# A change to a kernel

A Trainium2 kernel in raw Bass. Each change is traced through the code before it is run; then its result is given, and at the end why.

## The inputs

From the reference program:

~~~python
D_MODEL = 1024
BATCH = 1
SEQ = 512
DEPTH = 1
N_ATTN_HEADS = 8
HEAD_DIM = 64
ATTN_WIDTH = N_ATTN_HEADS * HEAD_DIM
N_CONV_GROUPS = 8
CONV_GROUP_DIM = 64
CONV_WIDTH = N_CONV_GROUPS * CONV_GROUP_DIM
CONV_KSIZE = 3
D_FF = 2816
Q_BLOCK = 128
N_SUBLAYERS = 3
N_MOD = 3
EPS = 1e-6
FFN_RES_WEIGHT = 0.5
MIX_IN_WIDTH = 3 * CONV_WIDTH + 3 * ATTN_WIDTH + 2 * D_MODEL
CHUNK = 64
PLE_DIM = 256
GMLP_GROUPS = 8
GMLP_GROUP_DIM = 128
GMLP_WIDTH = GMLP_GROUPS * GMLP_GROUP_DIM
GMLP_BLOCK = 128
FOX_HEADS = 16
FOX_HEAD_DIM = 64
FOX_WIDTH = FOX_HEADS * FOX_HEAD_DIM
CONV_WIDTH_2 = 3
N_BRANCH = 2
IN_COLS = 2 * GMLP_WIDTH + 3 * FOX_WIDTH + FOX_HEADS + N_BRANCH * D_MODEL
_drawn_inputs = setup_inputs
def setup_inputs(seed=0):
    out = dict(first_inputs(seed))
    for name, value in second_inputs(seed + 1).items():
        if name != "x":
            out[name + "_2"] = value
    return out
def setup_inputs(seed=0):
    import zlib
    import numpy as np
    out = dict(_drawn_inputs(seed))
    spreads = {}
    factors = {'norm1_g': 8.0,
     'norm2_g': 6.278,
     'b_merge': 8.0,
     'norm3_g': 45.82,
     'norm_mix_g_2': 4.313,
     'gmlp_ln_g_2': 8.0,
     'gmlp_ln_b_2': 8.0,
     'norm_ffn_g_2': 12.215,
     'conv_b_2': 12.459,
     'norm_ple_g_2': 200.0,
     'norm_final_g_2': 22.534,
     'gmlp_b_s_2': 3.014,
     'p_2': 8.0,
     'w_ple_2': 8.0,
     'w_ple_gate_2': 8.0}
    for name, (base, spread) in spreads.items():
        noise = np.random.default_rng([zlib.crc32(name.encode()), seed]).standard_normal(out[name].shape)
        drawn = base * np.exp(spread * noise) if base else spread * noise
        out[name] = __import__('jax').numpy.asarray(drawn.astype(out[name].dtype))
    for name, factor in factors.items():
        out[name] = (out[name] * factor).astype(out[name].dtype)
    return out
~~~

## The kernel

This version passes the check below. Parts that the changes do not touch are left out, as marked.

~~~python
from contextlib import ExitStack
import concourse.bass as bass
from concourse import mybir
F32 = mybir.dt.float32
F32R = mybir.dt.float32r
ACT = mybir.ActivationFunctionType
ALU = mybir.AluOpType
AX_X = mybir.AxisListType.X
P = 128
S = 512
D = 1024
DT = D // P
DFF = 2816
FT = DFF // P
ST = S // P
HD = 64
# ... lines 17 to 20 left out
Q_SCALE = HD ** -0.5
RING = 4
LEAD = 3
SLOT = 8 * P
FFN_PARTS = [(0, 12, (6, 6)), (12, 10, (5, 5))]
Q_OFF = {3: 0, 2: 512, 0: 896, 1: 1024}
K_OFF = {0: 0, 1: 512, 3: 896, 2: 1024}
PACK = 1280
T_PARTS = [((0,), 0, 512), ((1, 3), 512, 512), ((2,), 1024, 256)]
B_DENSE, B_S, B_T, B_O = 0, 1, 4, 7
def plan():
    at, n = {}, 0
# ... lines 33 to 36 left out
        at[name] = n
# ... lines 38 to 46 left out
def build(nc, a, out):
# ... lines 48 to 50 left out
    with ctx:
        base_addr = 16512
        cursor = [base_addr]
        def place(name, shape, dt, offset=None):
            size = 4
            for x in shape[1:]:
                size *= x
            at = cursor[0] if offset is None else offset
            if offset is None:
                cursor[0] += (size + 31) // 32 * 32
            t = nc.alloc_sbuf_tensor_at(name, shape, dt, offset=at)
            return t
# ... lines 63 to 73 left out
        ones_r = place("ones_r", [P, P], F32R)
# ... lines 75 to 83 left out
        tmp = place("tmp", [P, 2 * S], F32)
        sq = place("sq", [P, 2 * S], F32)
        ssq = place("ssq", [P, S], F32)
        late = cursor[0]
# ... lines 88 to 91 left out
        row = 4 * S
        def rows(n):
            return region + n * row
# ... lines 95 to 97 left out
        ada_at = end - 8 * row
        ada_acc = place("ada_acc", [P, 2 * D], F32, ada_at)
        ada_ring = place("ada_ring", [P, 4 * S], F32, ada_at + 4 * row)
        ah = place("ah", [P, 12 * S], F32R, rows(0))
        al = place("al", [P, 12 * S], F32R, rows(12))
        prod = place("prod", [P, 2 * S], F32, rows(24))
        assert rows(32) <= ada_at
# ... lines 105 to 112 stand in the diff
            t["pr"] = place(tag + "pr", [P, 2 * PACK], F32, at_pr)
            return t, at
        o1h = place("o1h", [P, AT * S], F32R, rows(0))
        o1l = place("o1l", [P, AT * S], F32R, rows(4))
        cb1 = place("cb1", [P, AT * S], F32, rows(8))
        t1, at = attention_tiles("a1_", rows(17), rows(12))
        t1["x"] = place("x1", [P, 2 * PACK], F32, at)
        assert at + 8 * PACK <= ada_at
        t1["oh"], t1["ol"] = o1h, o1l
# ... lines 122 to 128 left out
        m2h = place("m2h", [P, DT * S], F32R, late)
# ... lines 130 to 133 left out
        t2, at = attention_tiles("a2_", rows(30), rows(8))
        assert at <= end
        t2["oh"], t2["ol"] = o2h, o2l
        bnst = place("bnst", [P, ST * 8 * 6], F32, rows(13))
        bnmv = place("bnmv", [P, ST * 2], F32, rows(13) + 768)
        rstd = place("rstd", [P, ST], F32, rows(13) + 832)
# ... lines 140 to 146 stand in the diff
        gvh = place("gvh", [P, S], F32R, rows(8))
        gvl = place("gvl", [P, S], F32R, rows(9))
        gwh = place("gwh", [P, 2 * P], F32R, rows(10))
        gwl = place("gwl", [P, 2 * P], F32R, rows(10) + 1024)
        gsm = [place(f"gsm{x}", [P, 4 * P], F32, at) for x, at in enumerate((rows(11), rows(12), late, late + row))]
        ptok = place("ptok", [P, ST * 256], F32, rows(0))
        pxh = place("pxh", [P, 2 * S], F32R, rows(2))
# ... lines 154 to 162 stand in the diff
        def tile(t, m, w=S):
# ... lines 164 to 172 stand in the diff
        C_CW0, C_CW1, C_NMIX, C_NFFN, C_NPLE, C_FIN = P, P + 44, P + 88, P + 96, P + 104, P + 112
        C_CW2, C_CB, C_KW = 2 * P, 2 * P + 44, 2 * P + 88
        VROWS = (120, 120, 100)
# ... lines 176 to 201 left out
        mods_done = sem("mods_done")
        derived = sem("derived")
        def stage_sems(tag, names):
# ... lines 205 to 212 stand in the diff
        G = stage_sems("gmlp", "stat aggr sd rinv ld0 ld1 ld2 ld3 mask0 mask w_tr w_hi w_lo n1 n2 n3 v_hi v_lo mix z bs a a_hi a_lo")
        PL = stage_sems("ple", "ld tr hi lo sg t h")
        FN = stage_sems("final", "ld tr sq sum rms inv y")
        zeroed = sem("zeroed")
# ... lines 217 to 226 left out
        CREDITS_PE = ahead(RING, chunk_done) + ahead(1, A["att1"]["av"], A["att2"]["av"], G["mix"])
        CREDITS_ACT = ahead(2, F["gate"], F["hi"], CV["c"], G["z"], PL["sg"]) \
            + ahead(1, MG["sa"], MG["sb"], A["att1"]["p"], A["att2"]["s_free"])
        CREDITS_DVE = ahead(RING, w_lo) + ahead(8, F["step"]) \
# ... lines 231 to 237 stand in the diff
        def _(sp):
            def load(c, it, src):
                r, kt = c % RING, src.shape[1]
                dst = raw[:, r * SLOT:r * SLOT + kt * P].rearrange("p (k n) -> p k n", n=P)
                sp.wait_ge(w_lo, c + 1 + it)
                sp.sem_inc(slots_taken, 1)
                sp.dma_start(dst, src).then_inc(raw_ld[r], 16)
# ... lines 245 to 247 left out
            def load_ffn(f, w_gu, w_down):
                for (j0, tiles, kts), (gb, db) in zip(FFN_PARTS, chunks[f]):
                    with sp.Fori(0, tiles // 2) as i:
# ... lines 251 to 329 left out
        def _(pe):
            def mm3(dst, lh, ll, rh, rl, first, last):
                pe.matmul(dst, lh, rh, start=first, stop=False, skip_group_check=True)
                pe.matmul(dst, lh, rl, start=False, stop=False, skip_group_check=True)
                return pe.matmul(dst, ll, rh, start=False, stop=last, skip_group_check=True)
            def dense(c, it, b, kt, xh, xl, k0=0, first=True, last=True, ready=None):
                r = c % RING
                pe.wait_ge(w_lo, RING + c + 1 + it)
                for k in range(kt):
# ... lines 339 to 342 left out
                    mm = mm3(bank(b), wh[:, w], wl[:, w], xh[:, x], xl[:, x], first and k == 0, last and k == kt - 1)
                mm.then_inc(chunk_done, 1)
            def dense_pair(c, banks, kt, xh, xl, ready):
                pe.wait_ge(w_lo, RING + c + 2)
                for k in range(kt):
                    pe.wait_ge(ready[0], ready[1] + k + 1)
                    x = slice(k * S, (k + 1) * S)
                    for n, b in enumerate(banks):
                        r = (c + n) % RING
                        w = slice(r * SLOT + k * P, r * SLOT + (k + 1) * P)
                        mm = mm3(bank(b), wh[:, w], wl[:, w], xh[:, x], xl[:, x], k == 0, k == kt - 1)
                        if k == kt - 1:
                            mm.then_inc(chunk_done, 1)
            def u_at(norm):
                return (u_ready, 2 + 8 * norm)
            def mean_square(q):
                pe.wait_ge(ssq_add, 9 * q + 10)
                pe.matmul(bank(B_O), mean_w[:, :], ssq[:, :], start=True, stop=True).then_inc(ms_done, 1)
            def ffn(f, conv):
                s_, q, n0, r0 = F, RES_ROUND[f], FT * ORDER[f], DT * ORDER[f]
                for part, ((j0, tiles, kts), (gb, db)) in enumerate(zip(FFN_PARTS, chunks[f])):
# ... lines 364 to 382 left out
                    with pe.Fori(0, DT // 2) as i:
                        for mm in range(2):
                            if part == 0:
                                pe.wait_ge(s_["res"], r0 + mm + 1 + 2 * i)
                            else:
                                pe.wait_ge(h_new, 8 * q + mm + 1 + 2 * i)
                            for x in range(2):
                                k0 = x * kts[0]
                                dense(db + 2 * mm + x, 4 * i, 4 + mm, kts[x], ah, al, k0, x == 0, x == 1,
                                      (s_["lo"], 2 + n0 + j0 + k0) if mm == 0 else None)
            def ada_reduce(group):
                count = 1 if group == 3 else 2
                pe.wait_ge(ada_add, 8 * (2 * group + count))
                for v in range(count):
                    for m in range(DT):
                        x = pe.matmul(bank(6, v * DT + m, 1), ada_acc[:, v * D + m * P:v * D + (m + 1) * P],
                                      one_col[:, :], start=True, stop=True, skip_group_check=True)
                x.then_inc(ada_red, 1)
            def scores(t, A_, g, hh, kind):
                for i in (3, 2, 0, 1):
# ... lines 403 to 411 stand in the diff
                mm.then_inc(A_["s"], 1)
            def turn_probs(t, A_, hh):
                for x, (keys, _, _) in enumerate(T_PARTS):
                    for j in keys:
                        for i in range(j, ST):
                            mm = pe.transpose(bank(B_T, K_OFF[j] + (i - j) * P, P),
                                              t["pr"][:, hh * PACK + Q_OFF[i] + j * P:hh * PACK + Q_OFF[i] + (j + 1) * P],
# ... lines 419 to 431 stand in the diff
                def head_scores(p, hh):
                    if hh == 0:
                        pe.wait_ge(A_["q_lo"], p + 1)
                        pe.wait_ge(A_["k_lo"], p + 1)
                    pe.wait_ge(A_["s_free"], 2 * p + (hh + 1))
                    if kind == 2:
                        pe.wait_ge(A_["ncm"], 2 * p + (hh + 1))
                    scores(t, A_, p, hh, kind)
                def body(p, last):
                    pe.wait_ge(A_["k_lo"], p + 1)
                    dense(nb + 2, 4 * p, B_DENSE, DT, uh, ul)
                    if kind == 2:
                        pe.wait_ge(FG["y"], 1)
                    dense(nb + 3, 4 * p, B_T + 2, DT, uh, ul)
                    pe.wait_ge(A_["vt"], p + 1)
                    for j in range(ST):
                        mm = pe.transpose(bank(B_T + 1, j * P, P), sq[:, j * P:(j + 1) * P], ident[:, :])
                    mm.then_inc(A_["v_tr"], 1)
                    head_scores(p, 1)
                    pe.wait_ge(A_["p"], 2 * p + 2)
                    if kind == 2:
                        pe.wait_ge(A_["f_tok"], p + 1)
                    pe.wait_ge(A_["v_lo"], p + 1)
                    pe.wait_ge(A_["f"], p + 1)
# ... lines 456 to 462 stand in the diff
                        dense(nb + 5, 4 * p, B_DENSE, DT, uh, ul)
                    pe.wait_ge(A_["p"], 2 * p + 3)
                    turn_probs(t, A_, 1)
                    if not last:
                        head_scores(p + 1, 0)
                    values(t, A_, p, 1)
                    if kind == 2:
                        for j in range(ST):
                            mm = pe.transpose(bank(B_T, j * P, P), tmp[:, j * P:(j + 1) * P], ident[:, :])
                        mm.then_inc(A_["f_tr"], 1)
                if kind == 1:
                    dense_pair(nb, (B_DENSE, B_T), DT, uh, ul, u_at(norm))
                else:
                    dense_pair(nb - 1, (B_T + 2, B_DENSE), DT, uh, ul, u_at(norm))
# ... lines 477 to 517 left out
            for m in range(DT):
                if m >= 4:
                    pe.wait_ge(h_new, 2 + m - 3)
                for b in range(ST):
                    mm = pe.transpose(bank(m % 4, b * P, P), xtok[:, b * D + m * P:b * D + (m + 1) * P], ident[:, :])
                mm.then_inc(x_tr, 1)
            pe.wait_ge(vec_ld, 16 * N_VECS)
            for t, n in enumerate(VROWS):
                mm = pe.transpose(bank(7, t * P, n), vrow[0:n, t * P:(t + 1) * P], ident[0:n, 0:n])
# ... lines 527 to 530 left out
            for v in range(2):
                for m in range(DT):
                    mm = pe.matmul(bank(6, v * DT + m, 1), ada_acc[:, v * D + m * P:v * D + (m + 1) * P],
# ... lines 534 to 564 left out
            def mix_group(i, s):
# ... lines 566 to 569 left out
                for b in range(ST):
                    v = slice(b * P, (b + 1) * P)
                    w = slice((s % 2) * P, (s % 2 + 1) * P)
                    mm = mm3(bank(2 + s % 2, b * P, P), gvh[:, v], gvl[:, v], gwh[:, w], gwl[:, w], True, True)
# ... lines 574 to 591 left out
            for m in range(2):
                for b in range(ST):
                    mm = pe.transpose(bank(4 + m, b * P, P), ptok[:, b * 256 + m * P:b * 256 + (m + 1) * P], ident[:, :])
# ... lines 595 to 610 left out
            for b in range(ST):
                for m in range(DT):
                    mm = pe.transpose(bank(2 * b + m // 4, (m % 4) * P, P), h[:, m * S + b * P:m * S + (b + 1) * P], ident[:, :])
                mm.then_inc(FN["tr"], 1)
        @block.scalar
        def _(act):
# ... lines 617 to 624 left out
            def square_tile(q, m, r):
                act.wait_ge(h_new, m + (8 * q + 3))
                act.wait_ge(ssq_add, m + (9 * q + 1))
                act.activation(sq[:, r * S:(r + 1) * S], tile(h, m), ACT.Square).then_inc(sq_done, 1)
            def root(q):
                act.wait_ge(ms_done, q + 1)
                act.activation(rt[:, :], bank(B_O), ACT.Sqrt, bias=eps_col[:, 0:1]).then_inc(rms_done, 1)
            def norm(q, k, shift):
                if q > 0:
                    root(q)
                with act.Fori(0, DT // 2) as i:
                    for r in range(2):
                        m = 2 * i + r
                        act.wait_ge(norm_t, 8 * k + r + 1 + 2 * i)
                        src = tmp[:, r * S:(r + 1) * S]
                        if shift is None:
                            act.activation(tile(uh, m), src, ACT.Copy).then_inc(norm_hi, 1)
                        else:
                            act.activation(tile(uh, m), src, ACT.Identity, bias=mods[:, bass.ds(2 * i + (shift + r), 1)]).then_inc(norm_hi, 1)
            def ffn(f, conv):
                s_, q, n0, r0 = F, RES_ROUND[f], FT * ORDER[f], DT * ORDER[f]
                for part, ((j0, tiles, kts), (gb, db)) in enumerate(zip(FFN_PARTS, chunks[f])):
# ... lines 647 to 650 left out
                    with act.Fori(0, tiles // 2) as i:
                        for r in range(2):
# ... lines 653 to 656 left out
                            if conv:
                                act.wait_ge(s_["prod"], 1 + n0 + j)
                                act.activation(tmp[:, buf], bank(2 * r), ACT.Identity, bias=cols[:, bass.ds(2 * i + (C_CB + j0 + r), 1)],
                                               scale=cols[:, bass.ds(2 * i + (C_CW2 + j0 + r), 1)]).then_inc(s_["pre"], 1)
                                split(c + 1 + LEAD, 4 * i)
                                done(c + 1, 4 * i)
                                act.activation(sq[:, buf], bank(2 * r + 1), ACT.Identity, bias=cols[:, bass.ds(2 * i + (C_CB + FT + j0 + r), 1)],
                                               scale=cols[:, bass.ds(2 * i + (C_CW2 + FT + j0 + r), 1)]).then_inc(s_["pre"], 1)
                                act.wait_ge(s_["step"], 4 * j + 10)
                                act.activation(tmp[:, buf], tmp[:, buf], ACT.Gelu_apprx_tanh).then_inc(s_["pre"], 1)
                            else:
                                act.wait_ge(s_["prod"], 1 + n0 + j)
                                act.activation(sq[:, buf], bank(2 * r), ACT.Silu).then_inc(s_["gate"], 1)
                                split(c + 1 + LEAD, 4 * i)
                            act.wait_ge(s_["prod"], 3 + n0 + j)
                            act.activation(tile(ah, 2 * i + r), prod[:, buf], ACT.Copy).then_inc(s_["hi"], 1)
                    with act.Fori(0, DT // 2) as i:
                        for r in range(2):
                            for x in range(2):
                                split(db + 2 * r + x + LEAD, 4 * i)
                            if part == 1:
                                square_tile(q, 2 * i + r, r)
            def attention(name, t, kind, pairs):
# ... lines 680 to 690 stand in the diff
                    act.wait_ge(A_["p"], 2 * p + (hh + 1))
                    act.activation(x0, bank(B_S, 0, PACK), ACT.Abs).then_inc(A_["na"], 1)
                    act.wait_ge(A_["na"], 2 * p + (hh + 1))
                    act.activation(x0, x0, ACT.Exp, scale=-1.0).then_inc(A_["e"], 1)
                    act.wait_ge(A_["e"], 2 * p + (hh + 1))
                    act.activation(x0, x0, ACT.Ln, bias=one_col[:, 0:1]).then_inc(A_["ln"], 1)
                def probabilities(p, hh):
                    pr = hh * PACK
                    if kind == 1:
                        act.wait_ge(A_["s_free"], 2 * p + (hh + 2))
                        act.activation(t["pr"][:, pr:pr + PACK], t["x"][:, 0:PACK], ACT.Exp).then_inc(A_["p"], 1)
                    else:
                        act.wait_ge(A_["nm"], 2 * p + (hh + 1))
                        for i in range(ST):
                            c = slice(pr + Q_OFF[i], pr + Q_OFF[i] + (i + 1) * P)
# ... lines 706 to 708 left out
                        x.then_inc(A_["s_free"], 1)
                def turned_hi(p, hh):
                    act.wait_ge(A_["av"], 2 * p + (hh + 1))
                    for x, (_, c0, w) in enumerate(T_PARTS):
                        act.wait_ge(A_["t"], 6 * p + (3 * hh + x + 1))
                        act.activation(t["pth"][:, c0:c0 + w], bank(B_T, c0, w), ACT.Copy).then_inc(A_["t_hi"], 1)
# ... lines 715 to 719 left out
                def body(p, last):
                    c, it = nb + 2, 4 * p
                    done(c, it)
                    act.activation(sq[:, 0:S], bank(B_DENSE), ACT.Copy).then_inc(A_["vt"], 1)
                    split(c + LEAD, it)
                    if kind == 1:
                        probabilities(p, 0)
                    done(c + 1, it)
                    if kind == 1:
                        act.activation(tile(cb1, p), bank(B_T + 2), ACT.Copy).then_inc(A_["f"], 1)
                    else:
# ... lines 731 to 739 stand in the diff
                        log_terms(p, 1)
                    else:
                        probabilities(p, 1)
                    turned_hi(p, 0)
                    if not last:
                        q_hi(c + 2, it, p + 1)
# ... lines 746 to 760 stand in the diff
                    act.activation(ncum[0:16, :], sq[0:16, S:2 * S], ACT.Copy).then_inc(FG["hi"], 1)
                split(nb + LEAD, 0)
                k_hi(nb + 1, 0, B_T)
                split(nb + 1 + LEAD, 0)
                if kind == 1:
# ... lines 766 to 770 left out
            def merge(name, mh, bias):
                s_, nb, n0 = MG, AT_[name], DT * ORDER[name]
                act.preload_act_table(ACT.Sigmoid)
                with act.Fori(0, DT) as m:
                    for s, (sg, used) in enumerate(((s_["sa"], s_["t1"]), (s_["sb"], s_["t2"]))):
# ... lines 776 to 779 left out
                        act.activation(tmp[:, s * S:(s + 1) * S], bank(s), ACT.Sigmoid, **kw).then_inc(sg, 1)
# ... lines 781 to 783 left out
                    act.activation(tile(mh, m), sq[:, 0:S], ACT.Copy).then_inc(s_["hi"], 1)
# ... lines 785 to 807 left out
            with act.Fori(0, AT // 2) as i:
                for r in range(2):
# ... lines 810 to 812 left out
                    act.activation(sq[:, r * S:(r + 1) * S], bank(2 * r), ACT.Copy).then_inc(CV["c"], 1)
# ... lines 814 to 885 left out
        def _(dve):
# ... lines 887 to 903 left out
            def norm(q, k, gain, shift):
# ... lines 905 to 912 left out
                with dve.Fori(0, DT // 2) as i:
# ... lines 914 to 918 left out
                    for r in range(2):
                        m = 2 * i + r
                        dve.wait_ge(norm_hi, 8 * k + r + 1 + 2 * i)
                        src = tmp[:, r * S:(r + 1) * S]
# ... lines 923 to 941 left out
            def residual(m, b, gate, signal):
                hm = tile(h, m)
                if gate is None:
                    dve.tensor_tensor(hm, hm, bank(b), ALU.add).then_inc(signal, 1)
                else:
                    dve.scalar_tensor_tensor(hm, bank(b), gate[0][:, bass.ds(m + gate[1], 1)], hm, ALU.mult, ALU.add).then_inc(signal, 1)
            def ffn(f, conv, gate):
                s_, q, n0, r0 = F, RES_ROUND[f], FT * ORDER[f], DT * ORDER[f]
                for part, ((j0, tiles, kts), (gb, db)) in enumerate(zip(FFN_PARTS, chunks[f])):
                    with dve.Fori(0, tiles // 2) as i:
                        for r in range(2):
                            c, j = gb + 2 * r, 2 * i + (j0 + r)
                            buf = slice(r * S, (r + 1) * S)
                            other = bank(2 * r + 1)
                            if conv:
                                for x, acc in enumerate((tmp, sq)):
                                    split(c + x + LEAD, 4 * i)
                                    dve.wait_ge(s_["pre"], 3 * j + (x + 1))
                                    for tap, c_w in ((1, C_CW1), (2, C_CW0)):
# ... lines 961 to 964 left out
                                        dve.scalar_tensor_tensor(part_, bank(2 * r + x, 0, S - tap), w_, part_,
                                                                 ALU.mult, ALU.add).then_inc(s_["step"], 1)
# ... lines 967 to 975 left out
                            dve.tensor_tensor(prod[:, buf], factors[0], factors[1], ALU.mult).then_inc(s_["prod"], 1)
# ... lines 977 to 979 left out
                            dve.tensor_tensor(tile(al, 2 * i + r), prod[:, buf], tile(ah, 2 * i + r).bitcast(F32),
                                              ALU.subtract).then_inc(s_["lo"], 1)
# ... lines 982 to 984 left out
                    if part == 0 and f == "ffn2":
                        modulation(5, 8, 1)
                        half_gate(2, M_G2, 5)
                    if part == 1:
                        clear_sum(q)
                        dve.wait_ge(s_["res"], 2 + r0 + DT)
                    with dve.Fori(0, DT // 2) as i:
                        for r in range(2):
# ... lines 993 to 995 left out
                            residual(2 * i + r, 4 + r, gate, s_["res"] if part == 0 else h_new)
                            if part == 1:
                                add_square(q, 2 * i + r, r)
# ... lines 999 to 1016 stand in the diff
                    dve.wait_ge(FG["sp"], 1)
                    dve.tensor_tensor_scan(sq[0:16, S:2 * S], sq[0:16, 0:S], sq[0:16, 0:S], 0.0, ALU.add, ALU.max).then_inc(FG["cum"], 1)
                    dve.wait_ge(FG["hi"], 1)
# ... lines 1020 to 1026 stand in the diff
                    dve.wait_ge(A_["s"], 2 * p + (hh + 1))
                    for i in range(ST):
                        x = dve.tensor_reduce(small[:, M_NM + 4 * hh + i:M_NM + 4 * hh + i + 1], bank(B_S, Q_OFF[i], (i + 1) * P),
                                              AX_X, ALU.max, negate=True)
                    x.then_inc(A_["nm"], 1)
                def softplus(p, hh):
                    x0, z = t["x"][:, 0:PACK], bank(B_S, 0, PACK)
                    dve.wait_ge(A_["ln"], 2 * p + (hh + 1))
                    dve.scalar_tensor_tensor(x0, z, 0.0, x0, ALU.max, ALU.add).then_inc(A_["sp"], 1)
                def log_weights(p, hh):
                    g1 = 2 * p + (hh + 1)
                    x0, x1, z = t["x"][:, 0:PACK], t["x"][:, PACK:2 * PACK], bank(B_S, 0, PACK)
                    dve.wait_ge(A_["sp"], g1)
# ... lines 1040 to 1044 left out
                    dve.tensor_tensor(x0, z, x1, ALU.subtract).then_inc(A_["s_free"], 1)
                def normalise(p, hh):
                    g1 = 2 * p + (hh + 1)
                    dve.wait_ge(A_["s_free"], g1 + 1)
                    ri = slice(M_RI + 4 * hh, M_RI + 4 * hh + 4)
                    dve.reciprocal(small[:, ri], small[:, M_RS + 4 * hh:M_RS + 4 * hh + 4]).then_inc(A_["ri"], 1)
                    dve.wait_ge(A_["ri"], g1)
# ... lines 1052 to 1055 left out
                def turned_lo(p, hh):
                    for x, (_, c0, w) in enumerate(T_PARTS):
                        dve.wait_ge(A_["t_hi"], 6 * p + (3 * hh + x + 1))
                        dve.tensor_tensor(t["ptl"][:, c0:c0 + w], bank(B_T, c0, w), t["pth"][:, c0:c0 + w].bitcast(F32),
                                          ALU.subtract).then_inc(A_["t_lo"], 1)
                def body(p, last):
                    c, it = nb + 2, 4 * p
                    if kind == 1:
# ... lines 1064 to 1066 left out
                    else:
                        if not last:
                            forget_row(p, 0)
                        split(c + LEAD, it)
# ... lines 1071 to 1077 stand in the diff
                    if kind == 2:
                        if not last:
                            forget_row(p, 1)
                        normalise(p, 1)
                    turned_lo(p, 0)
                    if kind == 1:
                        softplus(p, 1)
                    if not last:
                        q_lo(p + 1)
                    if kind == 1:
# ... lines 1088 to 1100 stand in the diff
                            st = bnst[:, b * 48 + p * 6:b * 48 + p * 6 + 6] if isinstance(p, int) else bnst[:, bass.ds(p * 6 + b * 48, 6)]
                            dve.bn_stats(st, bank(B_T, b * P, P)).then_inc(G["stat"], 1)
                        for b in range(ST):
                            v = vtok[:, b * D + p * P:b * D + (p + 1) * P] if isinstance(p, int) else vtok[:, bass.ds(p * P + b * D, P)]
# ... lines 1105 to 1120 stand in the diff
                    body(p, False)
                body(pairs - 1, True)
            def merge(name, ml):
                s_, nb, n0 = MG, AT_[name], DT * ORDER[name]
                with dve.Fori(0, DT) as m:
# ... lines 1126 to 1128 left out
                    for x, (gate, out_) in enumerate(((s_["sa"], s_["t1"]), (s_["sb"], s_["t2"]))):
# ... lines 1130 to 1134 left out
                        dve.tensor_tensor(sq[:, x * S:(x + 1) * S], tmp[:, x * S:(x + 1) * S], bank(2 + x), ALU.mult).then_inc(out_, 1)
                    dve.wait_ge(s_["t2"], m + (n0 + 2))
                    dve.tensor_tensor(sq[:, 0:S], sq[:, 0:S], sq[:, S:2 * S], ALU.add).then_inc(s_["sum"], 1)
                    dve.wait_ge(s_["hi"], m + (n0 + 1))
                    dve.tensor_tensor(tile(ml, m), sq[:, 0:S], tile(mh_of[name], m).bitcast(F32), ALU.subtract).then_inc(s_["lo"], 1)
# ... lines 1140 to 1167 left out
            for k in range(DT):
                dve.wait_ge(wada_ld[k // 2], 32)
                for v in range(2):
                    acc = ada_acc[:, v * D:(v + 1) * D]
                    w = wada[:, (2 * k + v) * D:(2 * k + v + 1) * D]
                    if k == 0:
                        dve.tensor_scalar(acc, w, cact[:, 0:1], None, ALU.mult).then_inc(ada0, 1)
# ... lines 1175 to 1238 left out
            def normal_group(i, s):
                m, ln_g, ln_b = 4 * i + s, gsm[s][:, P:2 * P], gsm[s][:, 2 * P:3 * P]
                dve.wait_ge(G["v_lo"], m + 1)
                for b in range(ST):
                    src = vtok[:, b * D + m * P:b * D + (m + 1) * P] if isinstance(m, int) else vtok[:, bass.ds(m * P + b * D, P)]
# ... lines 1244 to 1257 left out
                dve.tensor_tensor(gvl[:, :], v_, gvh[:, :].bitcast(F32), ALU.subtract).then_inc(G["v_lo"], 1)
# ... lines 1259 to 1307 left out
            for b in range(ST):
                for x in range(2):
                    dve.scalar_tensor_tensor(yout[:, b * D + x * S:b * D + (x + 1) * S], bank(2 * b + x), small[:, 16 + b:17 + b],
                                             fgb[:, x * S:(x + 1) * S], ALU.mult, ALU.mult).then_inc(FN["y"], 1)
        @block.gpsimd
        def _(pool):
# ... lines 1314 to 1332 left out
            def vector(v, it, slot, last):
                acc = slot
                for k in range(DT):
# ... lines 1336 to 1338 left out
                    if k == 0:
                        pool.tensor_tensor(acc, ring[r], w, ALU.mult).then_inc(ada_add, 1)
                    else:
                        pool.tensor_tensor(ring[r], ring[r], w, ALU.mult).then_inc(ada_mul, 1)
                        pool.wait_ge(ada_mul, 7 * (v - 2) + k + 7 * it)
                        pool.wait_ge(ada_add, n + 8 * it)
                        pool.tensor_tensor(acc, acc, ring[r], ALU.add).then_inc(ada_add, 1)
                    if not (last and k >= DT - 2):
# ... lines 1347 to 1356 left out
                    vector(2 + x, 2 * group, ada_acc[:, x * D:(x + 1) * D], False)
            pool.wait_ge(ada_red, 4)
# ... lines 1359 to 1367 stand in the diff
            def load_group(m):
                ld, d = G[f"ld{m % 4}"], gsm[m % 4]
                pool.dma_start(d[:, 0:P], a["gmlp_w_s_2"][0, m]).then_inc(ld, 16)
                for x, v in enumerate((a["gmlp_ln_g_2"], a["gmlp_ln_b_2"])):
                    pool.dma_start(d[:, (1 + x) * P:(2 + x) * P], v[0:1, m * P:(m + 1) * P].partition_broadcast(P)).then_inc(ld, 16)
                pool.dma_start(d[:, 3 * P:4 * P], a["gmlp_b_s_2"][0, m:m + 1, :].partition_broadcast(P)).then_inc(ld, 16)
            pool.wait_ge(A["att2"]["t"], 6 * 8)
# ... lines 1375 to 1377 left out
            for m in range(DT):
# ... lines 1379 to 1383 left out
                pool.tensor_tensor(gsm[m % 4][:, 0:P], gsm[m % 4][:, 0:P], gmask[:, :], ALU.mult).then_inc(G["mask"], 1)
# ... lines 1385 to 1407 left out
~~~

## The check

Each version is built for the chip and then run in the instruction-level simulator with its race detector on. The run must end, and the outputs must be finite and agree with the reference within bounds. A version can fail by a data race, a semaphore race, a deadlock, NaN or inf, wrong values, a read of memory that it has not written, or a refusal by the build. The simulator fills memory that was never written with NaN and refuses most reads of bytes that still belong to an earlier tile. The race detector takes semaphore waits and drains, with what follows from them, as order. Queue order serves between TensorE's matmuls and transposes, except in the row-tile case below; on another engine it does not order a compute instruction's write after an earlier compute instruction's read, whatever the distance. It also counts as data races, when nothing orders them, two engines on one PSUM bank and 32-partition quadrant, reads included; two matmuls from different row tiles of one tiling mode into one bank and quadrant; and two Pool instructions in which different Q7 cores both read or both write the same 16 partitions, the cores being counted from each operand's start partition. A wait on an engine's compute instruction covers its earlier compute instructions. Most reads of SBUF or PSUM bytes last written under another tensor's name are refused, padding included.

## Change 1, to the kernel above

~~~diff
--- before.py
+++ after.py
@@ -105,8 +105,9 @@
         def attention_tiles(tag, at, at_pr):
             t = {}
             for name, width, dt in (
-                ("qh", 2 * S, F32R), ("ql", 2 * S, F32R), ("kh", S, F32R), ("kl", S, F32R),
-                ("vh", 1152, F32R), ("vl", 1152, F32R), ("pth", PACK, F32R), ("ptl", PACK, F32R),
+                ("qa", 2 * S, F32R), ("qb", 2 * S, F32R), ("ka", 2 * S, F32R),
+                *((("kb", 2 * S, F32R),) if tag == "a2_" else ()),
+                ("vv", ST * 2 * P, F32R), ("pth", PACK, F32R), ("ptl", PACK, F32R),
             ):
                 t[name] = place(tag + name, [P, width], dt, at)
                 at += 4 * width
@@ -140,7 +141,6 @@
         onehot = place("onehot", [P, 16], F32, rows(13) + 896)
         nbf = place("nbf", [16, 1], F32, rows(13) + 1024)
         ncum = place("ncum", [64, S], F32R, late)
-        ncm = [place("ncm0", [64, S], F32R, late + row), place("ncm1", [64, S], F32R, late - row)]
         gah = place("gah", [P, DT * S], F32R, rows(30))
         gal = place("gal", [P, DT * S], F32R, rows(38))
         assert rows(46) <= end
@@ -154,9 +154,14 @@
         pxl = place("pxl", [P, 2 * S], F32R, rows(4))
         fgb = place("fgb", [P, D], F32, rows(6))
         yout = place("yout", [P, ST * D], F32, rows(8))
-        def zeros(t):
-            return (t["qh"][HD:P, 0:S], t["qh"][0:HD, S:2 * S], t["ql"][HD:P, 0:S], t["ql"][0:HD, S:2 * S],
-                    t["vh"][:, :], t["vl"][:, :])
+        def own(hh):
+            return slice(hh * HD, (hh + 1) * HD)
+        def other(hh):
+            return slice((1 - hh) * HD, (2 - hh) * HD)
+        def head(t, part, hh):
+            return t[part, hh * S:(hh + 1) * S]
+        def spare_rows(t):
+            return [head(t["qb"], other(hh), hh) for hh in range(2)]
         ps = ctx.enter_context(nc.psum_tensor("ps", [P, 8 * S], F32))
         def bank(b, c0=0, w=S, p0=0, p1=P):
             return ps[p0:p1, b * S + c0:b * S + c0 + w]
@@ -164,9 +169,9 @@
             if isinstance(m, int):
                 return t[:, m * w:(m + 1) * w]
             return t[:, bass.ds(m * w, w)]
-        def v_head(t, hh):
-            x = hh * (S + HD)
-            return t[:, x:x + S].rearrange("p (j c) -> p j c", j=ST)[:, :, 0:HD]
+        def v_part(t, hh, low):
+            x = HD * (hh if not low else 1 - hh)
+            return t[:, :].rearrange("p (j h c) -> p j h c", j=ST, h=2)[:, :, hh, x:x + HD]
         def v_bank(hh):
             return bank(B_T + 1).rearrange("p (j h d) -> p j h d", j=ST, h=2)[:, :, hh, :]
         C_BADA, C_N1, C_N2, C_N3, C_BM, C_C = 0, 72, 80, 88, 96, 112
@@ -205,8 +210,8 @@
             return {n: sem(tag + "_" + n) for n in names.split()}
         F = stage_sems("ffn", "pre step gate prod hi lo res")
         ORDER = {"ffn1": 0, "ffn2": 1, "ffn3": 2, "merge1": 0, "merge2": 1}
-        A = {"att1": stage_sems("att1", "q_hi q_lo k_hi k_lo vt v_tr v_hi v_lo f s s_free p t t_hi t_lo av o_hi o_lo na e ln sp c"),
-             "att2": stage_sems("att2", "q_hi q_lo k_hi k_lo vt v_tr v_hi v_lo f f_tr f_tok s s_free nm ri p t t_hi t_lo av o_hi o_lo ncm")}
+        A = {"att1": stage_sems("att1", "q_hi q_lo k_hi k_lo vt v_tr v_hi v_lo f s s_free p t t_hi t_lo av o_x o_s o_hi o_lo na e ln sp c"),
+             "att2": stage_sems("att2", "q_hi q_lo k_hi k_lo vt v_tr v_hi v_lo f f_tr f_tok s s_free nm ri p t t_hi t_lo av o_x o_s o_hi o_lo ncm")}
         CV = stage_sems("conv1", "c v y hi lo init")
         MG = stage_sems("merge", "sa sb t1 t2 sum hi lo")
         FG = stage_sems("fgate", "y ny e ln sp cum hi init done")
@@ -231,7 +236,7 @@
             + ahead(2, F["prod"], F["lo"], F["res"]) \
             + ahead(2, h_new, u_ready, CV["v"], G["w_lo"], G["bs"], G["a"], PL["t"]) \
             + ahead(1, ssq_add, MG["t1"], MG["t2"], MG["lo"],
-                    A["att1"]["o_lo"], A["att2"]["o_lo"], A["att1"]["s_free"], A["att2"]["p"], A["att2"]["f_tok"],
+                    A["att1"]["o_s"], A["att2"]["o_s"], A["att1"]["o_lo"], A["att2"]["o_lo"], A["att1"]["s_free"], A["att2"]["p"], A["att2"]["f_tok"],
                     G["v_lo"], G["a_lo"])
         block = ctx.enter_context(nc.Block())
         @block.sync
@@ -403,9 +408,9 @@
                     w = (i + 1) * P
                     dst = bank(B_S, Q_OFF[i], w)
                     q = slice(hh * S + i * P, hh * S + (i + 1) * P)
-                    mm3(dst, t["qh"][:, q], t["ql"][:, q], t["kh"][:, 0:w], t["kl"][:, 0:w], True, False)
-                    if kind == 2:
-                        pe.matmul(dst, ones_r[0:64, :], ncm[hh][:, 0:w], start=False, stop=False, skip_group_check=True)
+                    c = slice(hh * S, hh * S + w)
+                    pe.matmul(dst, t["qa"][:, q], t["ka"][:, c], start=True, stop=False, skip_group_check=True)
+                    pe.matmul(dst, t["qb"][:, q], t["ka" if kind == 1 else "kb"][:, c], start=False, stop=False, skip_group_check=True)
                     mask = neg_strict if kind == 1 else neg_causal
                     mm = pe.matmul(bank(B_S, Q_OFF[i] + i * P, P), ident_r[:, :], mask[:, :], start=False, stop=True,
                                    skip_group_check=True)
@@ -419,13 +424,15 @@
                                               ident[:, :])
                     mm.then_inc(A_["t"], 1)
             def values(t, A_, p, hh):
+                pe.wait_ge(A_["o_s"], 2 * p + (hh + 1))
                 for x, (keys, _, _) in enumerate(T_PARTS):
                     pe.wait_ge(A_["t_lo"], 6 * p + (3 * hh + x + 1))
                     for j in keys:
-                        v = slice(hh * 512 + j * P, hh * 512 + (j + 1) * P)
+                        v = t["vv"][:, (2 * j + hh) * P:(2 * j + hh + 1) * P]
                         c = slice(K_OFF[j], K_OFF[j] + (ST - j) * P)
-                        mm = mm3(bank(B_O, j * P, (ST - j) * P), t["vh"][:, v], t["vl"][:, v], t["pth"][:, c], t["ptl"][:, c],
-                                 hh == 0 and j == 0, hh == 1 and x == 2)
+                        dst = bank(B_O, j * P, (ST - j) * P)
+                        pe.matmul(dst, v, t["pth"][:, c], start=j == 0, stop=False, skip_group_check=True)
+                        mm = pe.matmul(dst, v, t["ptl"][:, c], start=False, stop=x == 2, skip_group_check=True)
                 mm.then_inc(A_["av"], 1)
             def attention(name, t, kind, pairs, norm):
                 A_, nb = A[name], AT_[name]
@@ -456,7 +463,6 @@
                     turn_probs(t, A_, 0)
                     if not last:
                         dense(nb + 4, 4 * p, B_DENSE, DT, uh, ul)
-                    pe.wait_ge(A_["o_lo"], p + 1)
                     values(t, A_, p, 0)
                     if not last:
                         pe.wait_ge(A_["q_lo"], p + 2)
@@ -680,11 +686,21 @@
                 A_, nb = A[name], AT_[name]
                 def q_hi(c, it, p):
                     done(c, it)
-                    act.activation(t["qh"][0:HD, 0:S], bank(B_DENSE, 0, S, 0, HD), ACT.Copy, scale=Q_SCALE).then_inc(A_["q_hi"], 1)
-                    act.activation(t["qh"][HD:P, S:2 * S], bank(B_DENSE, 0, S, HD, P), ACT.Copy, scale=Q_SCALE).then_inc(A_["q_hi"], 1)
+                    for hh in range(2):
+                        src = bank(B_DENSE, 0, S, hh * HD, (hh + 1) * HD)
+                        act.activation(head(t["qa"], own(hh), hh), src, ACT.Copy, scale=Q_SCALE)
+                        act.activation(head(t["qa"], other(hh), hh), src, ACT.Copy, scale=Q_SCALE).then_inc(A_["q_hi"], 1)
                 def k_hi(c, it, b=B_DENSE):
                     done(c, it)
-                    act.activation(t["kh"][:, :], bank(b), ACT.Copy).then_inc(A_["k_hi"], 1)
+                    for hh in range(2):
+                        src = bank(b, 0, S, hh * HD, (hh + 1) * HD)
+                        if kind == 2:
+                            act.activation(head(t["kb"], own(hh), hh), src, ACT.Copy)
+                        act.activation(head(t["ka"], own(hh), hh), src, ACT.Copy).then_inc(A_["k_hi"], 1)
+                def o_cross(p, hh):
+                    act.wait_ge(A_["av"], 2 * p + (hh + 2))
+                    act.wait_ge(A_["o_s"], 2 * p + (hh + 1))
+                    act.activation(tmp[own(hh), S:2 * S], bank(B_O, 0, S, (1 - hh) * HD, (2 - hh) * HD), ACT.Copy).then_inc(A_["o_x"], 1)
                 def log_terms(p, hh):
                     x0 = t["x"][:, 0:PACK]
                     act.wait_ge(A_["s"], 2 * p + (hh + 1))
@@ -731,9 +747,8 @@
                         act.activation(tmp[:, 0:S], bank(B_T + 2), ACT.Gelu_apprx_tanh).then_inc(A_["f"], 1)
                     act.wait_ge(A_["v_tr"], p + 1)
                     act.wait_ge(A_["av"], 2 * p + 1)
-                    act.wait_ge(zeroed, 6 * kind)
                     for hh in range(2):
-                        x = act.activation(v_head(t["vh"], hh), v_bank(hh), ACT.Copy)
+                        x = act.activation(v_part(t["vv"], hh, False), v_bank(hh), ACT.Copy)
                     x.then_inc(A_["v_hi"], 1)
                     split(c + 1 + LEAD, it)
                     if kind == 1:
@@ -746,15 +761,16 @@
                         split(c + 2 + LEAD, it)
                     if kind == 1:
                         probabilities(p, 1)
+                    o_cross(p, 0)
                     if not last:
                         k_hi(c + 3, it)
                         split(c + 3 + LEAD, it)
                     turned_hi(p, 1)
                     if not last:
                         first_head(p + 1)
-                    act.wait_ge(A_["av"], 2 * p + 3)
-                    act.activation(tile(t["oh"], p), bank(B_O), ACT.Copy).then_inc(A_["o_hi"], 1)
-                act.wait_ge(zeroed, 4 if kind == 1 else 6 + 4)
+                    o_cross(p, 1)
+                    act.wait_ge(A_["o_s"], 2 * p + 3)
+                    act.activation(tile(t["oh"], p), sq[:, S:2 * S], ACT.Copy).then_inc(A_["o_hi"], 1)
                 q_hi(nb, 0, 0)
                 if kind == 2:
                     act.wait_ge(FG["cum"], 1)
@@ -999,18 +1015,25 @@
             def attention(name, t, kind, pairs):
                 A_, nb = A[name], AT_[name]
                 def q_lo(p):
-                    for hh, (p0, p1) in enumerate(((0, HD), (HD, P))):
+                    for hh in range(2):
                         dve.wait_ge(A_["q_hi"], 2 * p + (hh + 1))
-                        c_ = slice(hh * S, (hh + 1) * S)
-                        x = dve.scalar_tensor_tensor(t["ql"][p0:p1, c_], bank(B_DENSE, 0, S, p0, p1), Q_SCALE,
-                                                     t["qh"][p0:p1, c_].bitcast(F32), ALU.mult, ALU.subtract)
+                        x = dve.scalar_tensor_tensor(head(t["qb"], own(hh), hh), bank(B_DENSE, 0, S, hh * HD, (hh + 1) * HD), Q_SCALE,
+                                                     head(t["qa"], own(hh), hh).bitcast(F32), ALU.mult, ALU.subtract)
                     x.then_inc(A_["q_lo"], 1)
                 def k_lo(p, b=B_DENSE):
-                    dve.wait_ge(A_["k_hi"], p + 1)
-                    dve.tensor_tensor(t["kl"][:, :], bank(b), t["kh"][:, :].bitcast(F32), ALU.subtract).then_inc(A_["k_lo"], 1)
+                    for hh in range(2):
+                        dve.wait_ge(A_["k_hi"], 2 * p + (hh + 1))
+                        x = dve.tensor_tensor(head(t["ka"], other(hh), hh), bank(b, 0, S, hh * HD, (hh + 1) * HD),
+                                              head(t["ka"], own(hh), hh).bitcast(F32), ALU.subtract)
+                    x.then_inc(A_["k_lo"], 1)
+                def o_sum(p, hh):
+                    dve.wait_ge(A_["o_x"], 2 * p + (hh + 1))
+                    dve.wait_ge(A_["o_lo"], p + 1)
+                    dve.tensor_tensor(sq[own(hh), S:2 * S], bank(B_O, 0, S, hh * HD, (hh + 1) * HD), tmp[own(hh), S:2 * S],
+                                      ALU.add).then_inc(A_["o_s"], 1)
                 def forget_row(p, hh):
                     o = onehot[0:64, hh:hh + 1] if isinstance(p, int) else onehot[0:64, bass.ds(2 * p + (2 + hh), 1)]
-                    dve.tensor_scalar(ncm[hh][:, :], ncum[:, :].bitcast(F32), o, None, ALU.mult).then_inc(A_["ncm"], 1)
+                    dve.tensor_scalar(head(t["kb"], other(hh), hh), ncum[:, :].bitcast(F32), o, None, ALU.mult).then_inc(A_["ncm"], 1)
                 def forget_sums():
                     dve.wait_ge(FG["ln"], 1)
                     dve.scalar_tensor_tensor(sq[0:16, 0:S], tmp[0:16, 0:S], 0.0, sq[0:16, 0:S], ALU.max, ALU.add).then_inc(FG["sp"], 1)
@@ -1020,7 +1043,8 @@
                     dve.tensor_tensor(ncum[32:48, :], sq[0:16, S:2 * S], ncum[0:16, :].bitcast(F32), ALU.subtract).then_inc(FG["done"], 1)
                     dve.wait_ge(FG["done"], 5)
                     for hh in range(2):
-                        dve.tensor_scalar(ncm[hh][:, :], ncum[:, :].bitcast(F32), onehot[0:64, hh:hh + 1], None, ALU.mult).then_inc(A_["ncm"], 1)
+                        dve.tensor_scalar(head(t["kb"], other(hh), hh), ncum[:, :].bitcast(F32), onehot[0:64, hh:hh + 1], None,
+                                          ALU.mult).then_inc(A_["ncm"], 1)
                 def maxima(p, hh):
                     if kind == 1:
                         return
@@ -1071,7 +1095,7 @@
                         normalise(p, 0)
                     dve.wait_ge(A_["v_hi"], p + 1)
                     for hh in range(2):
-                        x = dve.tensor_tensor(v_head(t["vl"], hh), v_bank(hh), v_head(t["vh"], hh).bitcast(F32), ALU.subtract)
+                        x = dve.tensor_tensor(v_part(t["vv"], hh, True), v_bank(hh), v_part(t["vv"], hh, False).bitcast(F32), ALU.subtract)
                     x.then_inc(A_["v_lo"], 1)
                     maxima(p, 1)
                     split(c + 1 + LEAD, it)
@@ -1088,13 +1112,16 @@
                         log_weights(p, 1)
                     if not last:
                         split(c + 2 + LEAD, it)
+                    o_sum(p, 0)
+                    if not last:
                         k_lo(p + 1)
                         split(c + 3 + LEAD, it)
                     turned_lo(p, 1)
                     if not last:
                         maxima(p + 1, 0)
+                    o_sum(p, 1)
                     dve.wait_ge(A_["o_hi"], p + 1)
-                    dve.tensor_tensor(tile(t["ol"], p), bank(B_O), tile(t["oh"], p).bitcast(F32), ALU.subtract).then_inc(A_["o_lo"], 1)
+                    dve.tensor_tensor(tile(t["ol"], p), sq[:, S:2 * S], tile(t["oh"], p).bitcast(F32), ALU.subtract).then_inc(A_["o_lo"], 1)
                     if kind == 2:
                         dve.wait_ge(A_["f_tr"], p + 1)
                         for b in range(ST):
@@ -1105,16 +1132,14 @@
                             x = dve.tensor_copy(v, bank(B_T, b * P, P))
                         x.then_inc(A_["f_tok"], 1)
                 if kind == 1:
-                    for x in zeros(t)[:4]:
+                    for x in spare_rows(t):
                         dve.memset(x.bitcast(F32), 0.0).then_inc(zeroed, 1)
+                dve.wait_ge(zeroed, 2 * kind)
                 q_lo(0)
                 if kind == 2:
                     forget_sums()
                 split(nb + LEAD, 0)
                 k_lo(0, B_T)
-                if kind == 1:
-                    for x in zeros(t)[4:]:
-                        dve.memset(x.bitcast(F32), 0.0).then_inc(zeroed, 1)
                 split(nb + 1 + LEAD, 0)
                 maxima(0, 0)
                 with dve.Fori(0, pairs - 1) as p:
@@ -1359,9 +1384,9 @@
             vector(8, 0, ada_acc[:, 0:D], True)
             pool.wait_ge(h_new, 2 + 8 * 4)
             pool.dma_start(nbf[:, :], a["b_f_2"][0].rearrange("(h o) -> h o", o=1)).then_inc(FG["init"], 16)
-            for n, x in enumerate(zeros(t2)):
-                pool.memset(x.bitcast(F32), 0.0).then_inc(zeroed, 1)
-                pool.wait_ge(zeroed, 6 + n + 1)
+            for n, x in enumerate(spare_rows(t2)):
+                pool.memset(x.bitcast(F32), 1.0).then_inc(zeroed, 1)
+                pool.wait_ge(zeroed, 2 + n + 1)
             pool.memset(gmask[:, :], 1.0).then_inc(G["mask0"], 1)
             pool.wait_ge(G["mask0"], 1)
             pool.memset(gmask[0:64, 64:P], 0.0).then_inc(G["mask0"], 1)
~~~

### Trace

1. Hunks in order.
- Tiles: `qh ql kh kl vh vl` become `qa qb ka (kb) vv`; the `ncm` pair goes.
- Helpers `own`, `other`, `head`, `spare_rows`, `v_part` replace `zeros` and `v_head`.
- Semaphores `o_x` and `o_s` are added; `o_s` gets one DVE credit.
- PE: scores use two matmuls of 128 rows plus the mask. Values use two matmuls per key block, per head, in B_O (bank 7), gated by `o_s`; the `o_lo` wait goes.
- ACT: `q_hi` and `k_hi` write per half; `o_cross` writes `tmp[own, S:2S]`; `o_hi` reads `sq[:, S:2S]`; the `zeroed` waits go.
- DVE: `q_lo`, `k_lo`, `o_sum`, `forget_row` and `o_lo` change; `zeroed` is awaited at `2 * kind`.
- Pool: two memsets of 1.0 replace six of 0.0.

2. Is the score algebra right? For head 0, `qa` rows 0-63 and 64-127 both hold q_hi, and `ka` holds k_hi over k_lo, giving qh·kh + qh·kl. `qb` holds q_lo over zeros (kind 1) or ones (kind 2). Kind 1 adds ql·kh. Kind 2 uses `kb`, k_hi over the selected `ncum` rows, so ql·kh plus the forget row arrives in one matmul. Head 1 mirrors the halves. The sum matches the old one.

3. Are all operand bytes written under their new names? `qa` takes two ACT writes per head; `qb` takes `q_lo` plus the memset; `ka` takes ACT and DVE halves; `kb` takes ACT own and `forget_row` other. In `vv`, head 0 stores hi at columns 0-63 and lo at 64-127, head 1 the reverse, over all j. Nothing read by PE is left unwritten. The a2 set is 5·4096 + 2·5120 = 30720 bytes against 31744 before; a1 is 26624, so space shrinks.

4. Is `zeroed` counted properly? Kind 1 raises it to 2 on DVE, which waits for 2. Pool's two memsets wait for `h_new` 34, then reach 3 and 4, and DVE waits for 4. `q_lo` follows, and PE waits for `q_lo`, so the spare rows are ordered before the scores. ACT writes none of those rows, so its removed wait leaves no hole there.

5. Do ACT and DVE meet in one PSUM bank and quadrant? After the first `q_hi` increment DVE reads B_DENSE partitions 0-63 while ACT reads 64-127; `k_lo` behaves likewise. The Trainium skill's PSUM page allows different quadrants of one bank together. In `o_sum`, DVE waits for `o_x`, so ACT's B_O read is finished.

6. Counts for the first, middle and last pairs. `o_s` starts at 1. At p=0, `values(0,0)` needs 1; `o_cross(0,0)` needs `av` 2 (one credit) and `o_s` 1; `o_sum(0,0)` needs `o_x` 1 and `o_lo` 1, making `o_s` 2. `values(0,1)` needs 2; `o_cross(0,1)` needs `av` 3 and `o_s` 2; `o_sum(0,1)` makes 3; `o_hi` needs 3. At p=2 the needs are 5, 6 and 7; at att1's last p=3 they are 7, 8 and 9. Every need equals the preceding production.

7. Can that order cycle? ACT runs `turned_hi(p,0)`, `q_hi`, then kind 1's `probabilities(p,1)`, then `o_cross(p,0)`. The probabilities need DVE's `log_weights(p,1)`, which DVE issues before `o_sum(p,0)`. PE reaches `values(p,0)` without the new `k_lo`. For `o_cross(p,1)`, PE issues `head_scores(p+1,0)` before `values(p,1)`, and its `k_lo(p+1)` comes after `o_sum(p,0)` only. No cycle.

8. Are the new operands overwritten too early inside the loop? `k_hi` for p+1 follows the done wait on chunk `nb + 5`, which PE issues after `head_scores(p,1)`. `forget_row(p,0)` follows a maximum that waited for `s` of that head, and touches only that head's columns. `vv` is rewritten after `av` 2p+1. B_O's `start=j == 0` at each head covers all 512 columns. These hold.

9. The values sum: B_O own rows hold v_hi·p, the other rows v_lo·p, each over pth and ptl. `o_cross` moves the low half, `o_sum` adds. `o_hi` and `o_lo` read the sum after `o_s` and `o_hi`. Within a stage, `o_sum` waits for `o_lo >= p + 1`, protecting the previous pair's read of `sq`.

10. What protects the last pair's read of `sq[:, S:2S]`? Formerly the printed att1 lines used only `sq[:, 0:S]`. Now DVE's `o_lo` at p=3 reads `sq[:, S:2S]`. The convolution writes it on ACT: `act.activation(sq[:, r * S:(r + 1) * S], bank(2 * r), ACT.Copy).then_inc(CV["c"], 1)`, r=1. Attention fills `cb1` per pair, and its first dense pair carries the `u_at(norm)` readiness waits, so the convolution appears to follow att1.

11. Does a weight chunk impose the order? At the last body the loop uses chunks c and c+1, so the convolution's first three are c+2, c+3 and c+4. Bank 2 of r=1 would be its third, c+4, if two chunks serve each r. DVE splits that one at `split(c + 1 + LEAD, it)` with LEAD 3, well before `o_sum(p,1)` and `o_lo`. PE's `w_lo` wait for that chunk therefore covers no event after `o_lo`, and ACT's done wait inherits nothing more.

12. Do the other waits order it? PE's `values(3,1)` needs `turned_lo(3,1)`, before `o_lo`. `s_free` of the last head is earlier still. `CV["v"]` has two DVE credits, so a reuse wait for tile 1 on it could be met by the credits. ACT's last printed wait on DVE is `act.wait_ge(A_["o_s"], 2 * p + 3)`, reached before `o_lo` is issued. Lines 810 to 812 and the PE convolution lines are left out and could hold a further wait; none printed does. PE time for three chunks would separate the accesses in practice, but the detector takes only waits and drains as order.

13. Is `tmp[:, S:2S]` exposed the same way? Its last reader, `o_sum(3,1)`, is awaited by ACT through `o_s` 9. Before att1, norm's readers precede `u_ready`, PE and `av`. After att2, printed work on DVE follows `o_lo`. These are covered.

14. Weighing. Arithmetic, counts, space and PSUM sharing all hold on the printed lines. The one open place is the att1 hand-over: DVE's last `o_lo` reads `sq[:, S:2S]` while ACT's second convolution tile may write it with only earlier DVE events behind it. The forecast is a data race there, held with moderate confidence because the deciding lines are not printed.

Verdict before the run: it fails with a data race (chance of passing: 42 in 100).

### Result

The version passed the check. It also gave the right result on a Trainium2 chip.

## Why change 1 passed

A near version failed with a data race:

~~~text
RaceCondition: Serialization hazard (Pool instruction with Q7 core 0 writing SBUF partitions 64-79 then Pool instruction with Q7 core 4 writing SBUF partitions 64-79): the earlier instruction is Pool instruction #181 and engine Pool is only synchronized with Pool instructions through #179 when the current instruction issues; two Q7 cores both reading, or both writing, the same 16 SBUF partitions at the same time can corrupt data and hang the Pool engine (seen on trn2 hardware). Make the Pool engine wait for the earlier instruction's completion before it issues the current one.
Earlier instruction:
[cut]
~~~

From that version to this one:

~~~diff
--- before.py
+++ after.py
@@ -1385,6 +1385,7 @@
             pool.wait_ge(h_new, 2 + 8 * 4)
             pool.dma_start(nbf[:, :], a["b_f_2"][0].rearrange("(h o) -> h o", o=1)).then_inc(FG["init"], 16)
-            for x in spare_rows(t2):
+            for n, x in enumerate(spare_rows(t2)):
                 pool.memset(x.bitcast(F32), 1.0).then_inc(zeroed, 1)
+                pool.wait_ge(zeroed, 2 + n + 1)
             pool.memset(gmask[:, :], 1.0).then_inc(G["mask0"], 1)
             pool.wait_ge(G["mask0"], 1)
~~~

The new spare rows start at different partitions. For head 0, `head(t["qb"], other(hh), hh)` is partitions 64-127; for head 1 it is 0-63. The memset of `gmask[:, :]` that follows starts at partition 0 and spans all 128.

Cores are counted from the operand's start partition, a rule taken from the check and the message. Core 0 therefore writes 64-79 in the head-0 memset, and core 4 writes 64-79 in the `gmask` memset. The head-1 memset touches only 0-63, so it does not overlap the head-0 rows, and it shares its core map with `gmask`.

`pool.wait_ge(zeroed, 2 + n + 1)` closes the pair. DVE's two kind-1 memsets bring `zeroed` to 2, so the waits need 3 and 4, each reached by the memset just issued. The first wait already completes the head-0 memset.

The near version differs only in lacking that wait. Its message names core 0 then core 4 writing 64-79, with Pool synchronised through #179 and the earlier instruction #181. The later instruction is cut off, but the printed code leaves only the `gmask` memset: the head-1 memset does not touch 64-79, and the wait on `G["mask0"]` straight after the `gmask` memset covers the head-0 memset for everything later. The GPSIMD page of the Trainium skill also says consecutive Pool instructions are no barrier between cores. The kernel before change 1 had the same kind of wait, `pool.wait_ge(zeroed, 6 + n + 1)`.

The trace in hindsight. Step 14 drew the wrong forecast from steps 10 to 12; step 13 holds. It took the lack of a printed wait between DVE's last read of `sq[:, S:2S]` and the `CV["c"]` write as a sign that there is none, although step 12 had said that the left-out lines could hold one. The passing run reported no race there. Which line supplies the order is not printed, so step 14 should have left the place open and not based a verdict on it.

The place that could most easily have broken was not examined. Step 4 took `zeroed` only as order for DVE and PE, and never asked what orders one Pool memset before the next. The start partitions 64 and 0 in `spare_rows`, the full height of `gmask[:, :]`, and the core rule stated in the check would have shown the hazard. `pool.wait_ge(zeroed, 2 + n + 1)` would have shown it closed.

The byte totals in step 3 and the `o_s` counts in step 6 recount correctly.

To carry over. When a change re-cuts Pool memsets over partition ranges with different starts, map each operand's partitions to cores from its own start. Where two instructions have different cores both read, or both write, the same 16 partitions, check that Pool itself has a wait or an explicit drain that covers the earlier one's completion.
